# Placement of the runtime overflow-expert loop within the unrolled 64-expert MoE pipeline, and the state carried into it

A Trainium2 kernel in Tile, reviewed for correctness before it was run.

## The reference

~~~python
import jax, jax.numpy as jnp
from jax import lax
import numpy as np
D_MODEL = 1024
BATCH = 1
SEQ = 256
DEPTH = 1
CHUNK = 64
N_META = 16
EPS = 1e-6
DN_HEADS = 8
DN_HEAD_DIM = 128
DN_QK = DN_HEADS * DN_HEAD_DIM
DN_V = DN_HEADS * DN_HEAD_DIM
CONV_WIDTH = 4
GLA_HEADS = 4
GLA_KEY_DIM = 128
GLA_VAL_DIM = 256
GLA_QK = GLA_HEADS * GLA_KEY_DIM
GLA_V = GLA_HEADS * GLA_VAL_DIM
GLA_RANK = 16
GLA_TAU = 16.0
N_GROUPS = 8
EXPERTS_PER_GROUP = 8
N_EXPERTS = N_GROUPS * EXPERTS_PER_GROUP
TOP_K = 2
D_EXPERT = 512
MOE_BLOCK = 256
IN_SPLITS = (DN_QK, DN_QK, DN_V, DN_V, DN_HEADS, DN_HEADS,
             GLA_QK, GLA_QK, GLA_V, GLA_V, GLA_RANK, D_MODEL, D_MODEL)
D_IN = sum(IN_SPLITS)
kernel_name = 'streaming_hybrid_deltanet_gla_hmoe'
def rmsnorm(x, g):
    xf = x.astype(jnp.float32)
    y = xf * lax.rsqrt(jnp.mean(jnp.square(xf), axis=-1, keepdims=True) + EPS)
    return (y * g.astype(jnp.float32)).astype(x.dtype)
def l2norm(x):
    return x * lax.rsqrt(jnp.sum(jnp.square(x), axis=-1, keepdims=True) + EPS)
def causal_conv(x, w):
    k_w, L = w.shape[0], x.shape[1]
    xp = jnp.pad(x, ((0, 0), (k_w - 1, 0), (0, 0)))
    return sum(xp[:, j:j + L] * w[j] for j in range(k_w))
def chunkify(x, pad):
    x = jnp.pad(x, ((0, 0), (pad, 0)) + ((0, 0),) * (x.ndim - 2))
    b, lp = x.shape[:2]
    x = x.reshape((b, lp // CHUNK, CHUNK) + x.shape[2:])
    return x.transpose((1, 0, 3, 2) + tuple(range(4, x.ndim)))
def unchunkify(o, pad):
    n, b, h, c, dv = o.shape
    return o.transpose(1, 0, 3, 2, 4).reshape(b, n * c, h, dv)[:, pad:]
def gated_delta_rule(q, k, v, g, beta):
    L = q.shape[1]
    pad = (-L) % CHUNK
    dk, dv = q.shape[-1], v.shape[-1]
    q, k, v = [chunkify(t, pad) for t in (q * dk ** -0.5, k, v)]
    g, beta = chunkify(g, pad), chunkify(beta, pad)
    gc = jnp.cumsum(g, axis=-1)
    causal = jnp.tril(jnp.ones((CHUNK, CHUNK), bool))
    strict = jnp.tril(jnp.ones((CHUNK, CHUNK), bool), -1)
    diff = gc[..., :, None] - gc[..., None, :]
    decay = jnp.where(causal, jnp.exp(jnp.where(causal, diff, 0.0)), 0.0)
    kk = jnp.einsum('nbhid,nbhjd->nbhij', k, k)
    a_mat = jnp.where(strict, beta[..., None] * kk * decay, 0.0) + jnp.eye(CHUNK, dtype=jnp.float32)
    rhs = jnp.concatenate([v * beta[..., None], k * (beta * jnp.exp(gc))[..., None]], axis=-1)
    sol = lax.linalg.triangular_solve(a_mat, rhs, left_side=True, lower=True, unit_diagonal=True)
    u, w = sol[..., :dv], sol[..., dv:]
    qk = jnp.where(causal, jnp.einsum('nbhid,nbhjd->nbhij', q, k) * decay, 0.0)
    q_dec = q * jnp.exp(gc)[..., None]
    g_last = gc[..., -1]
    k_dec = k * jnp.exp(g_last[..., None] - gc)[..., None]
    def step(S, xs):
        qk_c, q_c, k_c, u_c, w_c, gl = xs
        v_new = u_c - jnp.einsum('bhcd,bhde->bhce', w_c, S)
        o = jnp.einsum('bhcd,bhde->bhce', q_c, S) + jnp.einsum('bhij,bhje->bhie', qk_c, v_new)
        S = S * jnp.exp(gl)[..., None, None] + jnp.einsum('bhcd,bhce->bhde', k_c, v_new)
        return S, o
    S0 = jnp.zeros(q.shape[1:3] + (dk, dv), jnp.float32)
    _, o = lax.scan(step, S0, (qk, q_dec, k_dec, u, w, g_last))
    return unchunkify(o, pad)
def gla_attention(q, k, v, log_a):
    L = q.shape[1]
    pad = (-L) % CHUNK
    dk, dv = q.shape[-1], v.shape[-1]
    q, k, v, log_a = [chunkify(t, pad) for t in (q * dk ** -0.5, k, v, log_a)]
    b = jnp.cumsum(log_a, axis=-2)
    b_mid = b[..., CHUNK // 2 - 1:CHUNK // 2, :]
    causal = jnp.tril(jnp.ones((CHUNK, CHUNK), bool))
    att = jnp.einsum('nbhid,nbhjd->nbhij', q * jnp.exp(b - b_mid), k * jnp.exp(b_mid - b))
    o_intra = jnp.einsum('nbhij,nbhje->nbhie', jnp.where(causal, att, 0.0), v)
    q_dec = q * jnp.exp(b)
    b_last = b[..., -1, :]
    k_dec = k * jnp.exp(b_last[..., None, :] - b)
    def step(S, xs):
        q_c, k_c, v_c, bl = xs
        o = jnp.einsum('bhcd,bhde->bhce', q_c, S)
        S = S * jnp.exp(bl)[..., :, None] + jnp.einsum('bhcd,bhce->bhde', k_c, v_c)
        return S, o
    S0 = jnp.zeros(q.shape[1:3] + (dk, dv), jnp.float32)
    _, o_inter = lax.scan(step, S0, (q_dec, k_dec, v, b_last))
    return unchunkify(o_inter + o_intra, pad)
def hybrid_mixer(h, w_in, conv_dn, a_log, dt_bias, norm_head_dn, w_proj_dn,
                 w_alpha, b_alpha, norm_head_gla, w_proj_gla, w_out):
    f32 = jnp.float32
    bsz, L, _ = h.shape
    proj = h @ w_in
    splits = np.cumsum(IN_SPLITS)[:-1].tolist()
    (q_dn, k_dn, v_dn, z_dn, a_dn, b_dn, q_gla, k_gla, v_gla, r_gla, lr_gla,
     gate_dn, gate_gla) = jnp.split(proj, splits, axis=-1)
    qkv = jax.nn.silu(causal_conv(jnp.concatenate([q_dn, k_dn, v_dn], -1), conv_dn)).astype(f32)
    q_dn, k_dn, v_dn = jnp.split(qkv, [DN_QK, 2 * DN_QK], axis=-1)
    q_dn = l2norm(q_dn.reshape(bsz, L, DN_HEADS, DN_HEAD_DIM))
    k_dn = l2norm(k_dn.reshape(bsz, L, DN_HEADS, DN_HEAD_DIM))
    v_dn = v_dn.reshape(bsz, L, DN_HEADS, DN_V // DN_HEADS)
    g = -jnp.exp(a_log.astype(f32)) * jax.nn.softplus(a_dn.astype(f32) + dt_bias.astype(f32))
    beta = jax.nn.sigmoid(b_dn.astype(f32))
    o_dn = gated_delta_rule(q_dn, k_dn, v_dn, g, beta)
    o_dn = rmsnorm(o_dn, norm_head_dn) * jax.nn.silu(z_dn.astype(f32).reshape(bsz, L, DN_HEADS, -1))
    y_dn = o_dn.reshape(bsz, L, DN_V).astype(h.dtype) @ w_proj_dn
    log_alpha = jax.nn.log_sigmoid((lr_gla @ w_alpha).astype(f32) + b_alpha.astype(f32)) / GLA_TAU
    o_gla = gla_attention(q_gla.astype(f32).reshape(bsz, L, GLA_HEADS, GLA_KEY_DIM),
                          k_gla.astype(f32).reshape(bsz, L, GLA_HEADS, GLA_KEY_DIM),
                          v_gla.astype(f32).reshape(bsz, L, GLA_HEADS, GLA_VAL_DIM),
                          log_alpha.reshape(bsz, L, GLA_HEADS, GLA_KEY_DIM))
    o_gla = rmsnorm(o_gla, norm_head_gla) * jax.nn.silu(r_gla.astype(f32).reshape(bsz, L, GLA_HEADS, GLA_VAL_DIM))
    y_gla = o_gla.reshape(bsz, L, GLA_V).astype(h.dtype) @ w_proj_gla
    merged = jax.nn.sigmoid(gate_dn) * y_dn + jax.nn.sigmoid(gate_gla) * y_gla
    return merged @ w_out
def hier_moe(h, w_group, b_group, w_router, b_router, w1, w3, w2):
    f32 = jnp.float32
    bsz, L, d = h.shape
    T = bsz * L
    xf = h.reshape(T, d)
    xr = xf.astype(f32)
    g_logits = xr @ w_group.astype(f32) + b_group.astype(f32)
    g_sel = jnp.argmax(g_logits, axis=-1)
    g_w = jnp.take_along_axis(jax.nn.softmax(g_logits, -1), g_sel[:, None], axis=1)[:, 0]
    e_logits = (xr @ w_router.astype(f32) + b_router.astype(f32)).reshape(T, N_GROUPS, EXPERTS_PER_GROUP)
    e_in = jnp.take_along_axis(e_logits, g_sel[:, None, None], axis=1)[:, 0]
    top_v, top_i = lax.top_k(e_in, TOP_K)
    gate = jax.nn.softmax(top_v, axis=-1) * g_w[:, None]
    expert_id = g_sel[:, None] * EXPERTS_PER_GROUP + top_i
    M = T * TOP_K
    flat_e = expert_id.reshape(M).astype(jnp.int32)
    flat_tok = jnp.repeat(jnp.arange(T, dtype=jnp.int32), TOP_K)
    order = jnp.argsort(flat_e)
    se, stok, sw = flat_e[order], flat_tok[order], gate.reshape(M)[order]
    sizes = jnp.bincount(flat_e, length=N_EXPERTS)
    starts = jnp.cumsum(sizes) - sizes
    padded = (sizes + MOE_BLOCK - 1) // MOE_BLOCK * MOE_BLOCK
    pends = jnp.cumsum(padded)
    pstarts = pends - padded
    slot = pstarts[se] + (jnp.arange(M, dtype=jnp.int32) - starts[se])
    n_blocks = M // MOE_BLOCK + N_EXPERTS
    P = n_blocks * MOE_BLOCK
    slot_tok = jnp.full((P,), T, jnp.int32).at[slot].set(stok)
    x_ext = jnp.concatenate([xf, jnp.zeros((1, d), xf.dtype)], axis=0)
    xb = x_ext[slot_tok].reshape(n_blocks, MOE_BLOCK, d)
    block_expert = jnp.clip(jnp.searchsorted(pends, jnp.arange(n_blocks) * MOE_BLOCK, side='right'),
                            0, N_EXPERTS - 1)
    def expert_block(args):
        xblk, e = args
        hid = jax.nn.silu(xblk @ w1[e]) * (xblk @ w3[e])
        return hid @ w2[e]
    yb = lax.map(expert_block, (xb, block_expert)).reshape(P, d)
    y = jnp.zeros((T, d), yb.dtype).at[stok].add(yb[slot] * sw[:, None].astype(yb.dtype))
    return y.reshape(bsz, L, d).astype(h.dtype)
def setup_inputs(seed: int = 0) -> dict:
    key = jax.random.key(seed)
    ks = jax.random.split(key, 24)
    def nrm(k, shape, scale):
        return jax.random.normal(k, shape, jnp.float32) * scale
    def gain(k, shape):
        return 1.0 + 0.05 * jax.random.normal(k, shape, jnp.float32)
    dt = jnp.exp(jax.random.uniform(ks[5], (DEPTH, DN_HEADS), jnp.float32,
                                    minval=float(np.log(1e-3)), maxval=float(np.log(1e-1))))
    return {
        'x': nrm(ks[0], (BATCH, SEQ, D_MODEL), 1.0),
        'meta_tokens': nrm(ks[1], (N_META, D_MODEL), 1.0),
        'norm_mix': gain(ks[2], (DEPTH, D_MODEL)),
        'w_in': nrm(ks[3], (DEPTH, D_MODEL, D_IN), D_MODEL ** -0.5),
        'conv_dn': nrm(ks[4], (DEPTH, CONV_WIDTH, DN_QK * 2 + DN_V), CONV_WIDTH ** -0.5),
        'a_log': jnp.log(jax.random.uniform(ks[6], (DEPTH, DN_HEADS), jnp.float32, minval=1.0, maxval=16.0)),
        'dt_bias': dt + jnp.log(-jnp.expm1(-dt)),
        'norm_head_dn': gain(ks[7], (DEPTH, DN_HEAD_DIM)),
        'w_proj_dn': nrm(ks[8], (DEPTH, DN_V, D_MODEL), DN_V ** -0.5),
        'w_alpha': nrm(ks[9], (DEPTH, GLA_RANK, GLA_QK), GLA_RANK ** -0.5),
        'b_alpha': nrm(ks[10], (DEPTH, GLA_QK), 0.1),
        'norm_head_gla': gain(ks[11], (DEPTH, GLA_VAL_DIM)),
        'w_proj_gla': nrm(ks[12], (DEPTH, GLA_V, D_MODEL), GLA_V ** -0.5),
        'w_out': nrm(ks[13], (DEPTH, D_MODEL, D_MODEL), D_MODEL ** -0.5),
        'norm_ffn': gain(ks[14], (DEPTH, D_MODEL)),
        'w_group': nrm(ks[15], (DEPTH, D_MODEL, N_GROUPS), D_MODEL ** -0.5),
        'b_group': nrm(ks[16], (DEPTH, N_GROUPS), 0.01),
        'w_router': nrm(ks[17], (DEPTH, D_MODEL, N_EXPERTS), D_MODEL ** -0.5),
        'b_router': nrm(ks[18], (DEPTH, N_EXPERTS), 0.01),
        'w1': nrm(ks[19], (DEPTH, N_EXPERTS, D_MODEL, D_EXPERT), D_MODEL ** -0.5),
        'w3': nrm(ks[20], (DEPTH, N_EXPERTS, D_MODEL, D_EXPERT), D_MODEL ** -0.5),
        'w2': nrm(ks[21], (DEPTH, N_EXPERTS, D_EXPERT, D_MODEL), D_EXPERT ** -0.5),
        'norm_final': gain(ks[22], (D_MODEL,)),
    }
def reference(x, meta_tokens, norm_mix, w_in, conv_dn, a_log, dt_bias, norm_head_dn, w_proj_dn,
              w_alpha, b_alpha, norm_head_gla, w_proj_gla, w_out, norm_ffn, w_group, b_group,
              w_router, b_router, w1, w3, w2, norm_final):
    bsz = x.shape[0]
    meta = jnp.broadcast_to(meta_tokens[None].astype(x.dtype), (bsz, N_META, D_MODEL))
    h = jnp.concatenate([meta, x], axis=1)
    for i in range(DEPTH):
        h = h + hybrid_mixer(rmsnorm(h, norm_mix[i]), w_in[i], conv_dn[i], a_log[i], dt_bias[i],
                             norm_head_dn[i], w_proj_dn[i], w_alpha[i], b_alpha[i],
                             norm_head_gla[i], w_proj_gla[i], w_out[i])
        h = h + hier_moe(rmsnorm(h, norm_ffn[i]), w_group[i], b_group[i], w_router[i], b_router[i],
                         w1[i], w3[i], w2[i])
    return rmsnorm(h, norm_final)[:, N_META:]
_drawn_inputs = setup_inputs
def setup_inputs(seed=0):
    import zlib
    import numpy as np
    out = dict(_drawn_inputs(seed))
    spreads = {}
    factors = {'b_group': 5.026, 'b_router': 13.187, 'norm_head_gla': 2.69}
    for name, (base, spread) in spreads.items():
        noise = np.random.default_rng([zlib.crc32(name.encode()), seed]).standard_normal(out[name].shape)
        drawn = base * np.exp(spread * noise) if base else spread * noise
        out[name] = __import__('jax').numpy.asarray(drawn.astype(out[name].dtype))
    for name, factor in factors.items():
        out[name] = (out[name] * factor).astype(out[name].dtype)
    return out
~~~

## The kernel before

This version deadlocked:

~~~text
DeadlockException: Deadlock detected!
Tile orep_6684 (needed by I-6790, InstTensorTensor from kernel.py::88) is waiting for a slot of tag 'orep' (without tag= or offset=, a tile's tag is its name) of pool 'w2p' (bufs=1); all of that tag's slots are held by orep_6158.
Tile xg_6276 (needed by I-6224, BassTileLoopBlock from kernel.py::1101) is waiting for a slot of tag 'xg' (without tag= or offset=, a tile's tag is its name) of pool 'w2p' (bufs=2); all of that tag's slots are held by xg_5829, xg_6161.
Tile ring3_6490 (needed by I-6491, InstDMACopy from kernel.py::130) is waiting for a slot of tag 'ring3' (without tag= or offset=, a tile's tag is its name) of pool 'ringa' (bufs=1); all of that tag's slots are held by ring3_6040.
Tile ring4_6493 (needed by I-6494, InstDMACopy from kernel.py::127) is waiting for a slot of tag 'ring4' (without tag= or offset=, a tile's tag is its name) of pool 'ringb' (bufs=1); all of that tag's slots are held by ring4_6043.
Tile ring5_6496 (needed by I-6497, InstDMACopy from kernel.py::127) is waiting for a slot of tag 'ring5' (without tag= or offset=, a tile's tag is its name) of pool 'ringb' (bufs=1); all of that tag's slots are held by ring5_6103.
Tile ring6_6563 (needed by I-6564, InstDMACopy from kernel.py::130) is waiting for a slot of tag 'ring6' (without tag= or offset=, a tile's tag is its name) of pool 'ringb' (bufs=1); all of that tag's slots are held by ring6_6106.
[cut]
~~~

Parts that the change does not touch are left out, as marked.

~~~python
import math
from contextlib import ExitStack
import numpy as np
import concourse.bass as bass
import concourse.tile as tile
from concourse import mybir
from concourse.bass import ds
F32 = mybir.dt.float32
F32R = mybir.dt.float32r
BF16 = mybir.dt.bfloat16
I32 = mybir.dt.int32
AF = mybir.ActivationFunctionType
ALU = mybir.AluOpType
AX = mybir.AxisListType
PSUM = bass.MemoryType.PSUM
P = 128
D = 1024
KT = D // P
NX = 256
NM = 16
T = NX + NM
EPS = 1e-6
NEG = -30000.0
NE = 64
CAP = 32
ITEMS = 16
O_Q, O_K, O_V, O_Z, O_A, O_B = 0, 1024, 2048, 3072, 4096, 4104
# ... lines 28 to 68 left out
def build(tc, a, dbg=None, stop=None):
    nc = tc.nc
    V, S, G, PE = nc.vector, nc.scalar, nc.gpsimd, nc.tensor
# ... lines 72 to 74 left out
def _body(tc, a, dbg, stop, ctx, nc, V, S, G, PE):
# ... lines 76 to 92 left out
    const = ctx.enter_context(tc.tile_pool(name="const", bufs=1))
    keep = ctx.enter_context(tc.tile_pool(name="keep", bufs=1))
    h = keep.tile([P, 2, D], F32, name="h")
    xv = a["x"].rearrange("b (t p) d -> p (b t) d", p=P)
    nc.sync.dma_start(h[:, 0], xv[:, 0])
    c1 = const.tile([P, CUT1], F32, name="c1")
# ... lines 99 to 119 left out
    def ring_half(n):
        e, part, hf = n // 6, n // 2 % 3, n % 2
        if hf == 0:
            slot = ring_free.pop(0)
            ring[e, part] = (slot[0].tile([P, 4096], F32, name=slot[1], bufs=1), slot)
# ... lines 125 to 142 left out
    acts = mx.enter_context(tc.tile_pool(name="acts", bufs=1))
    cm = acts.tile([P, CUT2 - CUT1], F32, name="cm")
    ctile.append((cm, CUT1, CUT2))
    small = acts.tile([P, 3 + 96 + 16], F32, name="small")
    convw = small[:, 3:99]
    tri = C("tri")
    wp = mx.enter_context(tc.tile_pool(name="wp", bufs=1))
    phase = ExitStack()
    late = [phase.enter_context(tc.tile_pool(name="dnp", bufs=1))]
    mr = ExitStack()
    xhl = mr.enter_context(tc.tile_pool(name="xhl", bufs=1, side="right"))
    wk = mr.enter_context(tc.tile_pool(name="wk", bufs=2, side="right"))
    pip = mx.enter_context(tc.tile_pool(name="pip", bufs=2, space=PSUM))
    pch = mx.enter_context(tc.tile_pool(name="pch", bufs=6, space=PSUM))
    def ps():
        return pch.tile([P, 512], F32, name="ch")
    def wt(shape, name, bufs=2, dt=F32):
        return wk.tile(shape, dt, name=name, bufs=bufs)
# ... lines 161 to 163 left out
    def lane(n):
        def f(shape, name, bufs=None, dt=F32):
            if name in slot_of:
                return wk.tile(shape, dt, name=f"lane{n}{slot_of[name]}", bufs=1)
            return wk.tile(shape, dt, name=name, bufs=2)
# ... lines 169 to 179 left out
    def slab_load(s):
        while slab_done[0] <= s and slab_done[0] < len(slabs):
            i = slab_done[0]
            src, off, n = slabs[i]
            t = wp.tile([P, KT, 256], F32, name="slab", bufs=2)
# ... lines 185 to 190 left out
    def split(src_ap, n, key, eng):
        wh = wp.tile([P, KT, P], F32R, name="wh", bufs=3)
        wl = wp.tile([P, KT, P], F32R, name="wl", bufs=3)
# ... lines 194 to 204 left out
    xh = xhl.tile([P, KT, T], F32R, name="xh")
    xl = xhl.tile([P, KT, T], F32R, name="xl")
    dnp = late[0]
    jk = dnp.tile([P, 4, 2, T], F32, name="kq", bufs=2).rearrange("p a b c -> p (a b c)")
    xm = dnp.tile([P, 4, 2, T], F32, name="kq", bufs=2).rearrange("p a b c -> p (a b c)")[:NM, :D]
    nc.sync.dma_start(xm, a["meta_tokens"])
    nmb = dnp.tile([P, 4, T], F32, name="vT", bufs=2).rearrange("p a b -> p (a b)")[:, :D]
# ... lines 212 to 215 left out
    wsp = dnp.tile([P, 4, T], F32, name="vT", bufs=2).rearrange("p a b -> p (a b)")[:, :D].rearrange("p (k c) -> p k c", k=KT)
# ... lines 217 to 243 left out
    dtb = acts.tile([P, 8], F32, name="dtb")
    S.dma_start(dtb, a["dt_bias"].to_broadcast([P, 8]))
    alb = acts.tile([P, 8], F32, name="alb")
    S.dma_start(alb, a["a_log"].to_broadcast([P, 8]))
    wal = acts.tile([P, 512], F32, name="wal")
    S.dma_start(wal[64:80], a["w_alpha"][0])
    S.dma_start(wal[80:81], a["b_alpha"])
    nfp = const.tile([P, KT], F32, name="nfp")
    V.tensor_copy(nfp, small[:, 107:115])
    wr = acts.tile([P, KT, 72], F32, name="wr")
# ... lines 254 to 258 left out
    brt = const.tile([P, 72], F32, name="brt")
# ... lines 260 to 286 left out
    dn = (acts.tile([P, 8, NX], F32R, name="dnh"), acts.tile([P, 8, NX], F32R, name="dnl"))
    gl, tg = [], []
    Sdn = dnp.tile([P, 8, P], F32, name="Sdn")
# ... lines 290 to 293 left out
    def conv_evac(p, out, c, lo):
        n = T - lo
        w = convw[:, 4 * c:4 * c + 4]
        acc = wt([P, T], "acc", bufs=2)
        act(acc[:, :n], p[:, lo:T], AF.Copy, scale=w[:, 3:4])
        for back in (1, 2, 3):
            b = max(0, back - lo)
            stt(acc[:, b:n], p[:, lo + b - back:T - back], w[:, 3 - back:4 - back], acc[:, b:n], ALU.mult, ALU.add)
        silu2(out, acc[:, :n], n)
    def evac(d, p):
        nm = d["name"]
# ... lines 305 to 319 left out
        elif kind == "z":
            z2[nm[1]] = dnp.tile([P, NX], F32, name="z2", bufs=6)
# ... lines 322 to 346 left out
    def product(p, w, mv, k0, k1):
        wh, wl = w
        mh, ml = mv
        for k in range(k0, k1):
            mm(p, wh[:, k], mh(k), start=(k == 0), stop=False)
            mm(p, wh[:, k], ml(k), start=False, stop=False)
            mm(p, wl[:, k], mh(k), start=False, stop=(k == KT - 1))
    def moving(d):
        m = d["mov"]
# ... lines 356 to 360 left out
    def dense(u0, u1):
        for u in range(u0, u1):
# ... lines 363 to 366 left out
            if d["name"] == ("y1", 0):
# ... lines 368 to 371 left out
                rtp = ctx.enter_context(tc.tile_pool(name="rtp", bufs=1, side="right", reuse_waits="tile"))
                ring_add(ctx.enter_context(tc.tile_pool(name="ringa", bufs=1, side="right", reuse_waits="tile")), RING1)
# ... lines 374 to 377 left out
            if d["name"][0] in ("k", "v") and d["name"][1] % 4 == 0:
                b = d["name"][1] // 4
                if d["name"][0] == "k":
                    kq[b] = dnp.tile([P, 4, 2, T], F32, name="kq", bufs=2)
                else:
                    vT[b] = dnp.tile([P, 4, T], F32, name="vT", bufs=2)
            mh, ml, n = moving(d)
            p = pip.tile([P, T], F32, name="ip")
# ... lines 386 to 393 left out
    abT = acts.tile([P, T], F32, name="abT")
# ... lines 395 to 398 left out
    ga = acts.tile([P, 3, 8], F32, name="ga")
    be = acts.tile([P, 3, 8], F32, name="be")
    gc = acts.tile([P, 2, 8], F32, name="gc")
    egc = acts.tile([P, 2, 8], F32, name="egc")
    negegc = acts.tile([P, 2, 8], F32, name="negegc")
    ekd = acts.tile([P, 2, 8], F32, name="ekd")
    egl = acts.tile([P, 2, 8], F32, name="egl")
    gmk = acts.tile([P, 3, 2], F32, name="gmk")
    ekm = acts.tile([P, 2], F32, name="ekm")
    la = acts.tile([P, 3, 512], F32, name="la")
# ... lines 409 to 472 left out
    X32 = [acts.tile([P, 4, 32], F32, name=f"X32{i}") for i in range(2)]
    X64 = [acts.tile([P, 4, 64], F32, name=f"X64{i}") for i in range(2)]
    for x in X32 + X64:
        G.memset(x, 0.0)
    def inverse(B, n, top, wt):
        W = n * P
# ... lines 479 to 508 left out
        for s in (8, 16):
            if s > top:
                break
            last = 2 * s > top
            px = ps()
            for m in range(n):
                mm(px[:, m * P:m * P + P], bs[:, m], Vt[:, m])
            X = wt([P, n, P], "X")
            act(fl(X), px[:, :W])
            if s == 8 and not last:
                bs = masked("lvl16")
            yield 1
            pv = ps()
            for m in range(n):
                mm(pv[:, m * P:m * P + P], X[:, m], Vv[:, m])
            if not last:
                pt = ps()
                for m in range(n):
# ... lines 527 to 564 left out
    def meta(b, wt):
# ... lines 566 to 591 left out
        B = wt([P, 1, P], "mB")
# ... lines 593 to 607 left out
    def pair(hp, wt):
# ... lines 609 to 667 left out
        B, QK = wt([P, 4, P], "B"), wt([P, 4, P], "QK")
# ... lines 669 to 729 left out
    half = acts.tile([P, 3], F32, name="half")
# ... lines 731 to 733 left out
    for i in range(2):
        t = acts.tile([P, 2, P], F32, name=f"attz{i}")
        G.memset(t, 0.0)
        attz.append(t)
    triu = acts.tile([P, P], I32, name="triu")
    V.tensor_copy(triu, tri)
    def gla(hd, wt):
# ... lines 741 to 762 left out
        E = wt([P, 1040], "gE")
# ... lines 764 to 805 left out
        po = ps()
        mm(po[:, 0:256], at[:, 0], vt[:, 0], start=True, stop=False)
        mm(po[:, 0:256], E[:, 0:P], S1, start=False, stop=True)
        mm(po[:, 256:512], at[:, 1], vt[:, 1], start=True, stop=False)
        mm(po[:, 256:512], E[:, P:256], S2, start=False, stop=True)
        ss, sc = wt([P, 2], "gss"), wt([P, 2], "gsc")
        junk = wt([P, 256], "gj")
# ... lines 813 to 859 left out
    def late_phase():
        phase.close()
        p = mx.enter_context(tc.tile_pool(name="glp", bufs=1, reuse_waits="tile"))
        gl.extend([p.tile([P, 8, NX], F32R, name="glh"), p.tile([P, 8, NX], F32R, name="gll")])
        tg.extend([p.tile([P, 8, NX], F32, name="tg1"), p.tile([P, 8, NX], F32, name="tg2")])
# ... lines 865 to 879 left out
    hph = rtp.tile([P, 2, KT, P], F32R, name="hph")
    hpl = rtp.tile([P, 2, KT, P], F32R, name="hpl")
    ssp = rtp.tile([P, 2, 4], F32, name="ssp")
    lgp = [ps(), ps()]
    for s in range(4):
        slab_load(min(s0 + s + 1, s0 + 3))
        p = [pip.tile([P, T], F32, name="ip") for _ in range(2)]
        for kh in range(2):
            wh, wl = wp.tile([P, 4, 256], F32R, name="wh", bufs=3), wp.tile([P, 4, 256], F32R, name="wl", bufs=3)
# ... lines 889 to 891 left out
            for t in range(2):
                o = p[t][:, 0:256]
                for k in range(4):
                    kk = 4 * kh + k
                    th, tl = mg[0][:, kk, t * P:t * P + P], mg[1][:, kk, t * P:t * P + P]
                    mm(o, th, wh[:, k], start=(kk == 0), stop=False)
                    mm(o, th, wl[:, k], start=False, stop=False)
                    mm(o, tl, wh[:, k], start=False, stop=(kk == KT - 1))
        pt = ps()
        for t in range(2):
# ... lines 902 to 905 left out
        hT = rtp.tile([P, 2, NX], F32, name="hT", bufs=2)
# ... lines 907 to 910 left out
        for t in range(2):
            hs = h[:, t, s * 256:s * 256 + 256]
            junk = rtp.tile([P, 256], F32, name="junk", bufs=1)
# ... lines 914 to 918 left out
    rst = const.tile([P, 2], F32, name="rst")
# ... lines 920 to 922 left out
    lg = const.tile([P, 2, 72], F32, name="lg")
# ... lines 924 to 929 left out
    mo = ctx.enter_context(tc.tile_pool(name="mo", bufs=1, reuse_waits="tile"))
    w2p = ctx.enter_context(tc.tile_pool(name="w2p", bufs=2, reuse_waits="tile"))
    pm = ctx.enter_context(tc.tile_pool(name="pm", bufs=1, space=PSUM, reuse_waits="tile"))
    c2 = mo.tile([P, CONSTS.shape[1] - CUT2], F32, name="c2")
# ... lines 934 to 936 left out
    def rt(shape, name):
        return mo.tile(shape, F32, name=name)
# ... lines 939 to 967 left out
    prk = pm.tile([P, 512], F32, name="misc")
    mm(prk[:, 0:64], C("strict"), oh[:, 0])
    mm(prk[:, 64:128], ones, oh[:, 0], start=True, stop=False)
    mm(prk[:, 64:128], C("strict"), oh[:, 1], start=False, stop=True)
    mm(prk[:, 128:192], ones, oh[:, 0], start=True, stop=False)
    mm(prk[:, 128:192], ones, oh[:, 1], start=False, stop=True)
    rp = rt([P, 2, 64], "rp")
    stt(rp, prk[:, 0:128].rearrange("p (t e) -> p t e", t=2), 1.0, oh, ALU.add, ALU.mult)
    cnt = rt([P, 64], "cnt")
    V.tensor_copy(cnt, prk[:, 128:192])
    gd, gs = rt(b8, "gd"), rt([P, 2], "gs")
    tt(gd, g8, gm[:, :, None].to_broadcast(b8), ALU.subtract)
    act(gd, gd, AF.Exp)
    V.tensor_reduce(gs, gd, axis=AX.X, op=ALU.add)
    dv, p1, p2 = rt([P, 2], "dv"), rt([P, 2], "p1"), rt([P, 2], "p2")
    tt(dv, v2, v1, ALU.subtract)
    act(dv, dv, AF.Exp)
    stt(p1, dv, 1.0, gs, ALU.add, ALU.mult)
    V.reciprocal(p1, p1)
    tt(p2, p1, dv, ALU.mult)
    w8, w8b, gate = rt(b8, "w8"), rt(b8, "w8b"), rt([P, 2, 64], "gate")
    tt(w8, o1, p1[:, :, None].to_broadcast(b8), ALU.mult)
    tt(w8b, o2, p2[:, :, None].to_broadcast(b8), ALU.mult)
    tt(w8, w8, w8b, ALU.add)
    spread(gate, w8)
    cd1, cd2 = rt([P, 2], "cd1"), rt([P, 2], "cd2")
    ec, eo = rt([P, 2, 64], "ec"), rt([P, 2, 64], "eo")
    tt(ec, rp, C2("ecode")[:, None, :].to_broadcast([P, 2, 64]), ALU.add)
    for cd, o_ in ((cd1, o1), (cd2, o2)):
        spread(eo, o_)
        tt(eo, eo, ec, ALU.mult)
        V.tensor_reduce(cd, eo, axis=AX.X, op=ALU.add)
    over = rt([P, 64, 7], "over")
    tt(over, cnt[:, :, None].to_broadcast([P, 64, 7]), C2("steps")[:, None, :].to_broadcast([P, 64, 7]), ALU.is_gt)
    nit, niti = rt([P, 1], "nit"), mo.tile([P, 1], I32, name="niti")
    V.tensor_reduce(nit, over.rearrange("p a b -> p (a b)"), axis=AX.X, op=ALU.add)
    V.tensor_copy(niti, nit)
    ov = over.rearrange("p a b -> p (a b)")
    tt(ov, ov, C2("icode"), ALU.mult)
    items, itemi = rt([P, ITEMS], "items"), mo.tile([P, ITEMS], I32, name="itemi")
    V.max(items[:, 0:8], ov)
    V.match_replace(out=ov, in_to_replace=items[:, 0:8], in_values=ov, imm_value=0.0)
    V.max(items[:, 8:16], ov)
    ts(items, items, 1.0, 1.0, ALU.max, ALU.subtract)
    V.tensor_copy(itemi, items)
    ts(itemi, itemi, 3, None, ALU.arith_shift_right)
    ts(items, items, 32.0, None, ALU.mult)
    ring_add(ctx.enter_context(tc.tile_pool(name="ringb", bufs=1, side="right", reuse_waits="tile")), RING2)
    ring_more()
    acc = pm.tile([P, 2, 2, 512], F32, name="acc")
    slots = C("slots")
    rg = rt([P, 2, 64, 2], "rg")
    V.tensor_copy(rg[:, :, :, 0], rst[:, :, None].to_broadcast([P, 2, 64]))
    V.tensor_copy(rg[:, :, :, 1], gate)
    XG, WOT, SC = {}, {}, {}
    def gather(xg, ohs, n):
        for k0 in range(0, KT, 512 // n):
            kn = min(KT, 512 // n)
            p = pm.tile([P, 512], F32, name="misc")
            for k in range(kn):
                o = p[:, k * n:k * n + n]
                for t in range(2):
                    mm(o, hph[:, t, k0 + k], ohs[:, t], start=(t == 0), stop=False)
                    mm(o, hpl[:, t, k0 + k], ohs[:, t], start=False, stop=(t == 1))
            tt(xg[:, k0:k0 + kn], p[:, :kn * n].rearrange("p (k x) -> p k x", k=kn),
               nfp[:, k0:k0 + kn, None].to_broadcast([P, kn, n]), ALU.mult)
            yield
    def group(g):
        es = slice(GR * g, GR * g + GR)
        ohs = w2p.tile([P, 2, GR * CAP], F32R, name="ohs")
        orep = w2p.tile([P, 2, GR, P], F32, name="orep", bufs=1)
        for t in range(2):
            tt(ohs[:, t].rearrange("p (e s) -> p e s", e=GR), rp[:, t, es][:, :, None].to_broadcast([P, GR, CAP]),
               slots[:, None, :CAP].to_broadcast([P, GR, CAP]), ALU.is_equal)
        XG[g] = w2p.tile([P, KT, GR * CAP], F32, name="xg")
        yield from gather(XG[g], ohs, GR * CAP)
        for t in range(2):
            tt(orep[:, t], rp[:, t, es][:, :, None].to_broadcast([P, GR, P]), slots[:, None, :].to_broadcast([P, GR, P]), ALU.is_equal)
        p = pm.tile([P, 512], F32, name="misc")
        for e in range(GR):
            for t in range(2):
                mm(p[:, 2 * e:2 * e + 2], orep[:, t, e], rg[:, t, GR * g + e], start=(t == 0), stop=(t == 1))
        SC[g] = w2p.tile([P, GR, 2], F32, name="sc")
        V.tensor_copy(SC[g], p[:, 0:2 * GR].rearrange("p (e c) -> p e c", c=2))
        yield
        for e0 in range(0, GR, 2):
            p = pm.tile([P, 512], F32, name="misc")
            for e in range(2):
                for t in range(2):
                    PE.transpose(p[:, (2 * e + t) * P:(2 * e + t + 1) * P], orep[:, t, e0 + e], ident)
            WOT[g, e0] = w2p.tile([P, 2, 2, P], F32, name="wot", bufs=4)
            act(WOT[g, e0], p.rearrange("p (e t x) -> p e t x", e=2, t=2))
            yield
    def up(xg, pieces, cols, sc):
        ph = pm.tile([P, 512], F32, name="h13")
        for k in range(KT):
            w = pieces[k // 4].rearrange("p (w k f) -> p w k f", w=2, k=4)
            for j in range(4):
                mm(ph[32 * j:32 * j + 32, 0:256], xg[:, k, cols], w[:, :, k % 4, j * P:j * P + P],
                   start=(k == 0), stop=(k == KT - 1))
        return swiglu(ph, sc)
    def swiglu(ph, sc):
        sl = w2p.tile([P, P], F32, name="sl")
        act(sl, ph[:, 0:P], AF.Silu, scale=sc[:, 0:1])
        hid = w2p.tile([P, P], F32, name="hid")
        stt(hid, ph[:, P:256], sc[:, 0:1], sl, ALU.mult, ALU.mult)
        return hid
    def turn(hid):
        p = pm.tile([P, 512], F32, name="misc")
        PE.transpose(p[:, 0:P], hid, ident)
        hT = w2p.tile([P, P], F32, name="hT")
        V.tensor_copy(hT, p[:, 0:P])
        return hT
    def down_mm(py, hT, w, j):
        for hf in range(2):
            mm(py[32 * j:32 * j + 32, hf * 512:hf * 512 + 512], hT[:, 32 * j:32 * j + 32], w[:, hf * 512:hf * 512 + 512])
    def scaled(py, sc):
        ys = w2p.tile([P, 1024], F32, name="ys")
        act(ys[:, 0:512], py[:, 0:512], AF.Copy, scale=sc[:, 1:2])
        ts(ys[:, 512:1024], py[:, 512:1024], sc[:, 1:2], None, ALU.mult)
        return ys
    def down(hT, w2t, sc):
        py = pm.tile([P, 1024], F32, name="y")
        w = w2t.rearrange("p (j d) -> p j d", j=4)
        for j in range(4):
            down_mm(py, hT, w[:, j], j)
        return scaled(py, sc)
    def back(out, wot, ys, start, stop):
        for t in range(2):
            for hf in range(2):
                mm(out[:, t, hf], wot[:, t], ys[:, hf * 512:hf * 512 + 512], start=start, stop=stop)
    def overflow():
        n_over = nc.values_load(niti[0:1, 0:1], min_val=0, max_val=ITEMS - 1)
        with tc.For_i(0, n_over) as it:
            ex = nc.values_load(itemi[0:1, ds(it, 1)], engines=(mybir.EngineType.SP,), min_val=0, max_val=NE - 1)
            dd = w2p.tile([P, 2, 2], F32, name="dd", bufs=1)
            base = items[:, ds(it, 1)]
            ts(dd[:, 0], cd1, base, None, ALU.subtract)
            ts(dd[:, 1], cd2, base, None, ALU.subtract)
            o1_, o2_ = (w2p.tile([P, 2, P], F32, name=n, bufs=1) for n in ("ov1", "ov2"))
            gt = w2p.tile([P, 2, 2], F32, name="ogt", bufs=1)
            ohs = w2p.tile([P, 2, GR * CAP], F32R, name="ohs")
            p, q = pm.tile([P, 512], F32, name="misc"), pm.tile([P, 512], F32, name="h13")
            for t in range(2):
                ts(o1_[:, t], slots, dd[:, 0, t:t + 1], None, ALU.is_equal)
                ts(o2_[:, t], slots, dd[:, 1, t:t + 1], None, ALU.is_equal)
                mm(q[:, 0:1], o1_[:, t], p1[:, t:t + 1], start=(t == 0), stop=False)
                mm(q[:, 0:1], o2_[:, t], p2[:, t:t + 1], start=False, stop=(t == 1))
            V.tensor_copy(gt[:, 0, 1:2], q[:, 0:1])
            q = pm.tile([P, 512], F32, name="h13")
            for t in range(2):
                tt(o1_[:, t], o1_[:, t], o2_[:, t], ALU.add)
                mm(q[:, 0:1], o1_[:, t], rst[:, t:t + 1], start=(t == 0), stop=(t == 1))
            V.tensor_copy(gt[:, 0, 0:1], q[:, 0:1])
            for t in range(2):
                V.tensor_copy(ohs[:, t, 0:CAP], o1_[:, t, 0:CAP])
                PE.transpose(p[:, t * P:t * P + P], o1_[:, t], ident)
            wot = w2p.tile([P, 2, 2, P], F32, name="wot", bufs=4)
            V.tensor_copy(wot[:, 0], p[:, 0:256].rearrange("p (t x) -> p t x", t=2))
            xg = w2p.tile([P, KT, GR * CAP], F32, name="xg")
            for _ in gather(xg[:, :, 0:CAP], ohs[:, :, 0:CAP], CAP):
                pass
            ph = pm.tile([P, 512], F32, name="h13")
            for k in range(KT):
                wo = w2p.tile([P, 1024], F32, name="ys")
                for w, src in enumerate((w1v, w3v)):
                    nc.sync.dma_start(wo[:, 512 * w:512 * w + 512], src[ds(ex, 1), :, k].rearrange("o p f -> (o p) f"))
                for j in range(4):
                    mm(ph[32 * j:32 * j + 32, 0:256], xg[:, k, 0:CAP], wo.rearrange("p (w f) -> p w f", w=2)[:, :, j * P:j * P + P],
                       start=(k == 0), stop=(k == KT - 1))
            hT = turn(swiglu(ph, gt[:, 0]))
            py = pm.tile([P, 1024], F32, name="y")
            for j in range(4):
                wo = w2p.tile([P, 1024], F32, name="ys")
                nc.sync.dma_start(wo, w2v[ds(ex, 1), :, j].rearrange("o p d -> (o p) d"))
                down_mm(py, hT, wo, j)
            ys = scaled(py, gt[:, 0])
            for t in range(2):
                py = pm.tile([P, 1024], F32, name="y")
                for hf in range(2):
                    mm(py[:, hf * 512:hf * 512 + 512], wot[:, 0, t], ys[:, hf * 512:hf * 512 + 512])
                tt(h[:, t], h[:, t], py, ALU.add)
    for _ in group(0):
        pass
    nxt = iter(())
    last = None
    for e in range(NE):
        g, i = divmod(e, GR)
        if i == 0:
            for _ in nxt:
                pass
            nxt = group(g + 1) if g + 1 < NE // GR else iter(())
        a0, a1 = ring_take(e, 0), ring_take(e, 1)
        hid = up(XG[g], (a0, a1), slice(CAP * i, CAP * i + CAP), SC[g][:, i])
        if last is not None:
            back(acc, *last, start=(e == 1), stop=False)
        hT = turn(hid)
        for _ in range(2):
            next(nxt, None)
        c0 = ring_take(e, 2)
        ys = down(hT, c0, SC[g][:, i])
        last = (WOT[g, i // 2 * 2][:, i % 2], ys)
        if e == OVER:
            overflow()
        ring_more()
        if e == NE - 2:
            for t in range(2):
                for hf in range(2):
                    mm(acc[:, t, hf], ident, h[:, t, hf * 512:hf * 512 + 512], start=False, stop=False)
    nfin = w2p.tile([P, D], F32, name="ys")
    S.dma_start(nfin, a["norm_final"][None, :].to_broadcast([P, D]))
    back(acc, *last, start=False, stop=True)
    for t in range(2):
        o = w2p.tile([P, D], F32, name="xg")
        ht = acc[:, t].rearrange("p a b -> p (a b)")
        ss = w2p.tile([P, 1], F32, name="rss")
        act(o, ht, AF.Square, accum_out=ss)
        ts(ss, ss, 1.0 / D, EPS, ALU.mult, ALU.add)
        power(ss, ss, "mhalf")
        stt(o, ht, ss, nfin, ALU.mult, ALU.mult)
        nc.sync.dma_start(a["out"][t * P:t * P + P], o)
GR = 4
OVER = 8
RING1 = 4
RING2 = 4
def layout(i):
    f = np.float32
    small = np.concatenate([
        i["norm_head_dn"][0].reshape(1, P).T, i["norm_head_gla"][0].reshape(2, P).T,
        i["conv_dn"][0].reshape(4, 24, P).transpose(2, 1, 0).reshape(P, 96),
        i["norm_ffn"][0].reshape(KT, P).T, i["norm_ffn"][0].reshape(P, KT)], 1)
    out = {k: np.ascontiguousarray(v) for k, v in i.items() if k not in ("norm_head_dn", "norm_head_gla", "conv_dn", "norm_ffn")}
    out["small"] = np.ascontiguousarray(small)
    out["consts"] = CONSTS
    return out
_SHAPE = (1, NX, D)
def kernel(**inputs):
    import concourse.bacc as bacc
    from concourse.bass_utils import run_bass_kernel_spmd
    arrays = layout({k: np.asarray(v) for k, v in inputs.items()})
    nc = bacc.Bacc("TRN2", target_bir_lowering=False, num_devices=1)
    a = {k: nc.dram_tensor(k, v.shape, mybir.dt.from_np(v.dtype), kind="ExternalInput").ap() for k, v in arrays.items()}
    a["out"] = nc.dram_tensor("out", (NX, D), F32, kind="ExternalOutput").ap()
    with tile.TileContext(nc) as tc:
        build(tc, a)
    r = run_bass_kernel_spmd(nc, [arrays], core_ids=[0])
    return r.results[0]["out"].reshape(_SHAPE)
~~~

## The change

The expert phase walks 64 experts with fixed 32-token capacity, prefetching the next group's gathered tokens while the current group computes. A runtime loop handles token blocks beyond the capacity and adds their result into `h`. The change runs that loop after expert 7, the last of its group, so that the old group's token tile can be given up to it. It also accumulates expert 7's output into `acc` before entering the loop, so the loop starts with nothing pending and both `ys` buffers free.

~~~diff
--- before.py
+++ after.py
@@ -1167,8 +1167,10 @@
         c0 = ring_take(e, 2)
         ys = down(hT, c0, SC[g][:, i])
         last = (WOT[g, i // 2 * 2][:, i % 2], ys)
         if e == OVER:
+            back(acc, *last, start=False, stop=False)
+            last = None
             overflow()
         ring_more()
         if e == NE - 2:
             for t in range(2):
@@ -1186,9 +1188,9 @@
         power(ss, ss, "mhalf")
         stt(o, ht, ss, nfin, ALU.mult, ALU.mult)
         nc.sync.dma_start(a["out"][t * P:t * P + P], o)
 GR = 4
-OVER = 8
+OVER = 7
 RING1 = 4
 RING2 = 4
 def layout(i):
     f = np.float32
~~~

## The check

The check is the build for the chip, then a run in the instruction-level simulator with its race detector on. The run must end, and the outputs must be finite and agree with the reference within bounds. The ways it can end:

A. it passes
B. a data race: two accesses to the same memory (SBUF, PSUM or DRAM) that nothing orders, a PSUM bank conflict among them
C. a semaphore race: a wait that different increments can meet, or an increment or clear that is not ordered with a wait and can change what the wait sees
D. deadlock or hang: instructions wait on each other for ever, whether the build finds the cycle, the simulator stops, or the run times out
E. NaN or inf turns up in an output or on the way
F. wrong values: finite, but they differ from the reference by more than the check allows
G. a read of memory that was never written or still holds another tile's data, or an access out of bounds
H. the build refuses the kernel: no space, an operand or instruction that the hardware rules do not allow, or a check of the builder such as low-precision accumulation
I. the chip stops the program with an error

## The review, before the run

**The old cycle.** At `OVER = 8`, `g=2, i=0`. The two `next(nxt, None)` calls had already started `group(3)`, so the two `xg` slots held XG[2] (needed by experts 8–11) and XG[3]. The loop's own `xg` had no slot, which matches the message.

**`xg` (2 slots) at `OVER = 7`.** `group` yields five times: two gather halves (`512 // 128 = 4` of 8 k-tiles each), one after SC, two for WOT. Experts 4, 5 and 6 make six calls, so `group(2)` is finished before expert 7. XG[1] is last read by `up` of expert 7, traced before `overflow()`. XG[2] stays live, and the loop takes XG[1]'s slot. XG[3] is first written at expert 8, after the loop's tile in tag order, so it cannot overtake. Closed.

**`wot` (4 slots).** WOT[1,0], WOT[1,2], WOT[2,0] and WOT[2,2] exist. WOT[1,0] is last read by expert 5's `back`, issued at expert 6. WOT[1,2] is last read by the new `back(acc, *last, start=False, stop=False)`. Two slots are free and the loop needs one.

**`ys` (2 slots).** Expert 6's tile is freed by the `back` at expert 7 and expert 7's by the new `back`. The loop's eight, four and one `ys` tiles rotate through both.

**Other tags in the loop.** All accessors of `ohs` for groups 1 and 2 precede the loop. `sl`, `hid` and `hT` are short-lived. `dd`, `ov1`, `ov2` and `ogt` belong to the loop alone. `orep` and `sc` are not used inside; an early `orep` for group 3 holds nothing the loop needs.

**PSUM.** `misc` 1 + `h13` 1 + `y` 2 + `acc` 4 = 8 banks. Inside the loop, the first `misc` is read into `wot` before `gather` takes the next. Each `h13` is copied or consumed before the next is written, and the `y` tiles follow one another. Expert 7's own uses of these tags all precede the loop.

**Accumulation in `acc`.** `start=(e == 1)` opens all four banks at expert 1 with expert 0's product. Expert 7 is added explicitly without start. `last = None` makes expert 8 skip `back`, and expert 9 adds expert 8. Each expert is added exactly once; the start is neither lost nor repeated. The closing `stop=True` remains on expert 63. No matmul in the loop touches an `acc` bank, so the open sums survive.

**Interleaved groups in `h13`.** The four `j` groups open over `k` use different 32-partition quadrants. The Trainium skill's PSUM page makes the zero region bank by quadrant, so one start cannot clear another's bits.

**`h`.** The loop adds into `h[:, t]`. The identity matmul that brings `h` into `acc` is at `e == NE - 2` = 62, so moving the loop from 8 to 7 stays well ahead of it. `hph` and `hpl` were built earlier and are not rewritten.

**Uninitialised reads.** The loop reads only `ohs[:, :, 0:CAP]`, `xg[:, k, 0:CAP]` and `wot[:, 0]`, all written in the same trip. `gt[:, 0]` gets both columns before `swiglu`.

**Shapes.** With `n=32`, `gather` makes one pass of 8 k-tiles, 256 columns of one bank. Final tiles `nfin` and `o` match the sizes of the `ys` and `xg` tags.

**Least trusted place.** The runtime loop sits among in-flight ring loads and long-lived tiles (XG[2], SC[2], WOT[2,*], ring pieces). Its back edge resets semaphores, and pools use `reuse_waits="tile"`. Tile generates this ordering, and the change adds no manual synchronisation. The previous version never got past scheduling, so nothing shown demonstrates its execution. The slot arithmetic closes the known cycle, and no second one was found.

Chances: A 69%, B 5%, C 4%, D 10%, E 1%, F 4%, G 2%, H 4%, I 1%.

Forecast: A

## The result

The version passed the check.

## Why

**The slot that failed before.** With `OVER = 8`, `XG[3]` stood before the loop in the code. At expert 8 (`g=2, i=0`) `nxt` becomes `group(3)`, and `for _ in range(2): next(nxt, None)` runs both gather passes into `XG[3]`. Then `overflow()` asks for its own `xg`. The tag has two slots, held by `XG[2]` and `XG[3]`, as the message says: "all of that tag's slots are held by xg_5829, xg_6161", with the waiter "needed by I-6224, BassTileLoopBlock".

The readers that would free those slots are the `up` calls of later experts, after the loop in the code. Each writes a new `h13` tile, and `h13` has one slot. Tiles of one tag are first written in code order, so these calls stand behind the loop's `h13` tiles. The loop waited for the later experts and they for the loop. That second half is read from the code.

**Why expert 7 works.** `group(2)` starts at expert 4 and yields five times: two from `gather` (`range(0, KT, 512 // n)` gives 0 and 4), one after `SC[g]`, two for `WOT`. Experts 4, 5 and 6 call it six times, so it is finished. `XG[1]` is last read by `up` of expert 7, before `overflow()`. The loop takes that slot, and `XG[3]`, first written at expert 8, comes after it in tag order. `OVER = 6` would have failed again: `XG[1]` is still owed to expert 7 and `XG[2]` is already gathered (not run).

**The sum in `acc`.** `back(acc, *last, start=(e == 1), stop=False)` opens the four banks with expert 0's product. The added `back(acc, *last, start=False, stop=False)` adds expert 7, and `last = None` makes expert 8 skip the deferred call. Expert 9 then adds expert 8, so each expert enters once. Without `last = None`, expert 7 would be added twice. With `OVER = 0` the flush would come before the start and expert 1 would skip it, so no matmul would open the sum. Neither was run.

**PSUM.** `misc`, `h13`, `y` and `acc` take 1 + 1 + 2 + 4 = 8 banks. No loop matmul writes `acc`, so no start in the loop clears its written-bits. The four column blocks of `h13` stay open together over `k`, but `ph[32 * j:32 * j + 32, 0:256]` puts them in separate quadrants, the unit in which the Trainium skill's PSUM page says the bits are cleared.

**`wot` and `h`.** `WOT[1,0]` is last read by expert 5's `back`, at expert 6. `WOT[1,2]` is last read by the new flush. One of their two slots serves the loop. The loop adds into `h` long before the identity matmul at `e == NE - 2` reads it.

**What is not settled.** Two things changed together. No run shows the move without the flush, or the reverse. The flush frees one `ys` slot, but the printed part of the old message names no `ys`, so its need is not shown.

Nor is the trip count of `For_i(0, n_over)` shown. The kernel routes its `NX = 256` tokens to two experts each, 512 assignments over 64 experts, 8 on average against `CAP = 32`, so the loop may have run zero times. The pass shows that the body schedules, not that its numbers are right.

## On a chip

The Trainium skill's PSUM page says that the hardware neither arbitrates nor stalls on a bank collision, so on a chip the pass rests on the semaphores that Tile generated around `acc`, `h13`, `misc` and `y`. Nothing shown is a chip run, and nothing shown says that the overflow loop was entered, so its indexed weight loads and its back edge remain open there.

## The review in hindsight

The forecast was right. The deciding step was the count under "`xg` (2 slots) at `OVER = 7`": five yields against six calls, `XG[1]` dead after expert 7, and `XG[3]` behind the loop in tag order. The second step that mattered was "Each expert is added exactly once", traced through the start at expert 1, the flush at 7, the skip at 8 and the resumption at 9.

Two gaps remain. The review says of the old version that the loop's `xg` "had no slot", but not why later experts could not go ahead and free one. The one-slot `h13` tag, written in code order, supplies that half of the cycle.

The review also works through the loop body trip by trip without asking whether the check enters it. The mean load of 8 per expert against `CAP = 32` would have raised that question, and it weakens what a pass says about the body's values.

## What to carry to other kernels

When a block that cannot be interleaved takes tiles from tags shared with a prefetching pipeline, count for each tag which tiles are live at that point and whether their last readers stand before or after the block in the code. A boundary where one generation of buffers has just died can supply the slot without a larger pool. When a deferred accumulation is flushed early, follow the start flag and the pending item through the next two trips, and check that each term enters once and the start is neither lost nor repeated.
